# A change to a kernel

A Trainium2 kernel in Tile. Each change is traced through the code before it is run; then its result is given, and at the end why.

## The inputs

From the reference program:

~~~python
D_MODEL = 2048
BATCH = 1
SEQ = 256
DEPTH = 1
N_META = 16
N_HEADS = 8
N_KV_HEADS = 2
HEAD_DIM = 128
ATTN_WIDTH = N_HEADS * HEAD_DIM
KV_WIDTH = N_KV_HEADS * HEAD_DIM
N_IDX_HEADS = 16
IDX_DIM = 64
TOPK_MAX = 256
CONV_WIDTH = D_MODEL // 2
CONV_K = 3
D_FF = 5632
ROPE_THETA = 500000.0
ROT_DIV = 4
Q_BLOCK = 128
EPS = 1e-6
kernel_name = "hybrid_dsa_shortconv_macaron_block"
SPLITS = [ATTN_WIDTH, KV_WIDTH, KV_WIDTH, N_IDX_HEADS * IDX_DIM, IDX_DIM, N_IDX_HEADS,
          CONV_WIDTH, CONV_WIDTH, CONV_WIDTH, D_MODEL, D_MODEL]
IN_COLS = int(sum(SPLITS))
SPLIT_POINTS = [int(v) for v in np.cumsum(SPLITS)[:-1]]
_drawn_inputs = setup_inputs
def setup_inputs(seed: int = 0) -> dict:
    key = jax.random.key(seed)
    ks = jax.random.split(key, 20)
    f32 = jnp.float32
    def w(k, shape, fan_in):
        return jax.random.normal(k, shape, f32) * (fan_in ** -0.5)
    def gain(k, shape):
        return 1.0 + 0.02 * jax.random.normal(k, shape, f32)
    L = DEPTH
    return {
        "x": jax.random.normal(ks[0], (BATCH, SEQ, D_MODEL), f32),
        "meta_tokens": jax.random.normal(ks[1], (N_META, D_MODEL), f32),
        "ffn1_norm_g": gain(ks[2], (L, D_MODEL)),
        "ffn1_w_gate": w(ks[3], (L, D_MODEL, D_FF), D_MODEL),
        "ffn1_w_up": w(ks[4], (L, D_MODEL, D_FF), D_MODEL),
        "ffn1_w_down": w(ks[5], (L, D_FF, D_MODEL), D_FF),
        "mix_norm_g": gain(ks[6], (L, D_MODEL)),
        "w_in": w(ks[7], (L, D_MODEL, IN_COLS), D_MODEL),
        "q_norm_g": gain(ks[8], (L, HEAD_DIM)),
        "k_norm_g": gain(ks[9], (L, HEAD_DIM)),
        "conv_w": w(ks[10], (L, CONV_K, CONV_WIDTH), CONV_K),
        "conv_b": 0.01 * jax.random.normal(ks[11], (L, CONV_WIDTH), f32),
        "w_attn_branch": w(ks[12], (L, ATTN_WIDTH, D_MODEL), ATTN_WIDTH),
        "w_conv_branch": w(ks[13], (L, CONV_WIDTH, D_MODEL), CONV_WIDTH),
        "w_out": w(ks[14], (L, D_MODEL, D_MODEL), D_MODEL),
        "ffn2_norm_g": gain(ks[15], (L, D_MODEL)),
        "ffn2_w_gate": w(ks[16], (L, D_MODEL, D_FF), D_MODEL),
        "ffn2_w_up": w(ks[17], (L, D_MODEL, D_FF), D_MODEL),
        "ffn2_w_down": w(ks[18], (L, D_FF, D_MODEL), D_FF),
    }
def setup_inputs(seed=0):
    import zlib
    import numpy as np
    out = dict(_drawn_inputs(seed))
    spreads = {}
    factors = {'ffn1_norm_g': 4.243,
     'q_norm_g': 84.061,
     'k_norm_g': 27.85,
     'conv_b': 48.138,
     'ffn2_norm_g': 7.819}
    for name, (base, spread) in spreads.items():
        noise = np.random.default_rng([zlib.crc32(name.encode()), seed]).standard_normal(out[name].shape)
        drawn = base * np.exp(spread * noise) if base else spread * noise
        out[name] = __import__('jax').numpy.asarray(drawn.astype(out[name].dtype))
    for name, factor in factors.items():
        out[name] = (out[name] * factor).astype(out[name].dtype)
    return out
~~~

## The kernel

This version passes the check below. Parts that the changes do not touch are left out, as marked.

~~~python
from contextlib import ExitStack
import numpy as np
import concourse.bass as bass
import concourse.tile as tile
from concourse import mybir
from concourse._compat import with_exitstack
F32 = mybir.dt.float32
F32R = mybir.dt.float32r
AF = mybir.ActivationFunctionType
ALU = mybir.AluOpType
AX = mybir.AxisListType
P = 128
D = 2048
KD = D // P
# ... lines 15 to 18 left out
SEQ = 256
META = 16
T = META + SEQ
H = 8
# ... lines 23 to 26 left out
CW = 1024
KC = CW // P
# ... lines 29 to 42 left out
SMALL = 3 * KD + 3 * KC + KC + 2 * HD
# ... lines 44 to 49 left out
WARM = 4, 4, 1
LINE = 64
PITCH = 5 * LINE
LATER = LINE - META
SUB = 1024
# ... lines 55 to 60 stand in the diff
JOBS = 46
LATE_FROM = 4
LATE_EVERY = 6
DOWN_MIXED = {6: (6, 8, 9, 10), 5: (5, 6, 7)}
LAST = 0, 5, 6, 1, 7, 2, 3, 4, 8, 9
RAW = 2048
LAG = dict(
# ... lines 68 to 74 stand in the diff
    return [(i, x) for i in chunks for x in ("ABCD" if i in mixed else "01")]
def down_chunks(g, d):
    return LAST if g and d else range(2 * GROUPS[g])
# ... lines 78 to 83 stand in the diff
        self.loads, self.subs = [], []
        self.raw, self.ready = {}, {}
        self.n_loaded = self.n_split = self.at = 0
        self.blocks, self.waiting, self.steps = [], [], []
        self.first = []
        self.kept, self.done = 0, set()
        self.more, self.turn, self.ahead = [], 0, AHEAD
        self.more_raw, self.n_raw = [], 0
    def add(self, src, n, width, cuts=()):
        per = min(SUB // width, SUB // P)
        g = len(self.loads)
        self.loads.append((src, n * width, cuts))
# ... lines 96 to 116 stand in the diff
                between.pop(0)()
        self.raw[self.n_loaded] = raw
        self.n_loaded += 1
    def load(self, upto, between=(), queues=()):
        between, queues = list(between), list(queues)
        while self.n_loaded < upto:
            self.load_one(between, queues)
    def fill(self):
        while self.n_loaded < min(len(self.loads), self.kept + RAW_BUFS + len(self.more_raw)):
            self.load_one()
# ... lines 127 to 134 stand in the diff
            nc.scalar.activation(hi[:, :n], raw, AF.Copy)
            nc.vector.tensor_sub(lo[:, :n], raw, hi[:, :n].bitcast(F32))
            self.ready[self.n_split] = [
                (hi[:, i * width : (i + 1) * width], lo[:, i * width : (i + 1) * width]) for i in range(kk)
            ]
            self.n_split += 1
            self.done.update(done)
            while self.kept in self.done:
                self.kept += 1
            self.fill()
    def place(self):
        if self.more:
            self.turn = (self.turn + 1) % (SPLIT_BUFS + len(self.more))
            if self.turn < len(self.more):
                return self.more[self.turn]
        return [self.split_pool.tile([P, SUB], F32R, name=n) for n in ("whi", "wlo")]
    def put(self, fn, slot):
        (self.waiting if slot % 2 else self.first).append((self.at + slot // 2, fn))
    def later(self, fn, lag=1, least=0):
        self.waiting.append((max(self.at + lag - 1, least), fn))
    def early(self, fn, lag=1, least=0):
        self.first.append((max(self.at + lag - 1, least), fn))
# ... lines 157 to 161 left out
    def next(self):
        if not self.blocks:
# ... lines 164 to 166 left out
            self.split(self.at + 1 + self.ahead)
# ... lines 168 to 180 left out
def tile_decoder_layer(
# ... lines 182 to 199 left out
    wgu2: bass.AP,
    wd2: bass.AP,
    out: bass.AP,
):
    nc = tc.nc
    const = ctx.enter_context(tc.tile_pool(name="const", bufs=1))
    raw_pool = ctx.enter_context(tc.tile_pool(name="rawp", bufs=RAW_BUFS))
    split_pool = ctx.enter_context(tc.tile_pool(name="splitp", bufs=SPLIT_BUFS))
    tmp = ctx.enter_context(tc.tile_pool(name="tmp", bufs=2))
    psum = ctx.enter_context(tc.tile_pool(name="psum", bufs=MM_BUFS, space=bass.MemoryType.PSUM))
    ctx.enter_context(tc.manual_schedule())
    st = Stream(nc, raw_pool, split_pool)
    def chunks(src, i0, i1, width=P):
        for i in range(i0, i1):
            st.add(src[i], RAW // width, width)
    st.add(wgu1[0], RAW // P, P, (4, 8, 12))
    st.add(wgu1[1], RAW // P, P, (4, 8))
# ... lines 217 to 224 left out
    chunks(wcv, 0, 3 * KC)
    chunks(wgc, 0, KD * 3 // 2, 512)
    chunks(wga, 0, KD * 3 // 2, 512)
    chunks(wo, 0, KD, 512)
    gu = down = 0
    made = []
# ... lines 231 to 241 stand in the diff
            sums = {i: scratch.tile([P, RAW], F32, name=f"sums{down + i}") for i in now}
            made += [(wd2[down + i], x) for i, x in sums.items()]
            for i, name in order(down_chunks(g, d), now):
                st.add_part(name, wd2[down + i], sums.get(i))
# ... lines 246 to 254 left out
    dense = flat[:, : KD * 2 * SEQ].rearrange("p (k i t) -> p k i t", k=KD, i=2)
    beyond = flat[:, KD * 2 * SEQ :].rearrange("p (i c) -> p i c", i=2)
# ... lines 257 to 259 left out
    sums = const.tile([P, 4, 2], F32, name="sums")
# ... lines 261 to 266 left out
    tmp.tile([P, 48], F32, name="fill", bufs=1)
# ... lines 268 to 285 left out
    st.later(tables, 16)
    o = 3 * KD
    gains = [first[:, :KD]] + [small[:, i * KD : (i + 1) * KD] for i in (1, 2)]
    cw = small[:, o : o + 3 * KC].rearrange("p (c k) -> p c k", k=3)
    cb = small[:, o + 3 * KC : o + 4 * KC]
    gq = small[:, o + 4 * KC : o + 4 * KC + HD]
    gk = small[:, o + 4 * KC + HD : o + 4 * KC + 2 * HD]
    def mm_tile(name="mm"):
        return psum.tile([P, 512], F32, name=name, tag="mm")
    def aux_tile(name="aux"):
        return psum.tile([P, 2, 512], F32, name=name, tag="aux", bufs=2)
# ... lines 297 to 303 left out
        nc.tensor.matmul(ps, whi, xhi, start=first, stop=False)
        nc.tensor.matmul(ps, whi, xlo, start=False, stop=False)
# ... lines 306 to 332 left out
    def quads(c, m, x, mixed, chunks, after_mixed, tail=False):
# ... lines 334 to 337 left out
        for i, name in order(chunks, mixed):
# ... lines 339 to 345 left out
            else:
                s1, s2, s3, s4 = (lambda part, q=q, i=i: mixed[i](q, part) for q in range(4))
# ... lines 348 to 353 left out
        at = 0
# ... lines 355 to 377 left out
    def split_into(hi, lo, src):
        nc.scalar.activation(hi, src, AF.Copy)
        nc.vector.tensor_sub(lo, src, hi.bitcast(F32))
    def parts(at):
        return (lambda k, c0=0, c1=T: act[:, k, 0, at + c0 : at + c1]), (
            lambda k, c0=0, c1=T: act[:, k, 1, at + c0 : at + c1]
        )
    def next_act(d, gain, c0, at, by_vector=False):
# ... lines 386 to 393 left out
    def square(d, c0):
        x = h[:, d, c0:]
        to = ssq[d % 2][:, c0:]
        sq = to if d < 2 else tmp.tile([P, T], F32, name="sq")[:, c0:]
        nc.scalar.activation(sq, x, AF.Square)
        if d > 1:
            nc.vector.tensor_add(to, to, sq)
    def rsqrt(dst, src, shape, scale, view=lambda x: x):
        n, m = shape
        v, y, z = (view(tmp.tile([P, T], F32, name=f"rs_{i}", bufs=1)[:n, :m]) for i in "vyz")
        def root():
            nc.vector.tensor_scalar(v, src, scale, EPS, op0=ALU.mult, op1=ALU.add)
            nc.scalar.activation(z, v, AF.Sqrt)
        def inverse():
# ... lines 408 to 411 left out
            nc.vector.tensor_mul(dst, y, z)
        return root, inverse
    def turned(dst, src, rows, cols):
        nc.vector.transpose(dst[rows * 32 : rows * 32 + 32], src[cols * 32 : cols * 32 + 32])
    def norm(row, lag, cols=False):
        box = {}
# ... lines 418 to 434 left out
        st.later(total, lag)
        st.early(across, lag + 1)
        st.later(lambda: box[0][0](), lag + 1)
        st.later(inverse, lag + 2)
    def start_tiles(two, n, xhi, xlo):
        four = [two[i // 2][:, i % 2, :] for i in range(4)]
        for k in range(KD):
            for ps in four:
# ... lines 443 to 465 stand in the diff
        with tc.tile_pool(name="ffn1", bufs=2, reuse_waits="tile") as fp:
            mid = fp.tile([P, FHALF, 2, PITCH], F32R, name="mid", bufs=1)
            i_hi, i_lo = (mid[:, :, i, PITCH - n :] for i in range(2))
            def gate(pg, box):
                box["t"] = fp.tile([P, n], F32, name="t")
                nc.vector.tensor_mul(box["t"], pg[:, :n], R)
            def silu(box):
                box["s"] = fp.tile([P, n], F32, name="s")
                nc.scalar.activation(box["s"], box["t"], AF.Silu)
            def times(pu, box):
                box["v"] = fp.tile([P, n], F32, name="v")
# ... lines 477 to 483 stand in the diff
            for c in range(2):
                for f in range(FHALF):
                    box = {}
                    side = int(c == 0 and f < 2)
                    if side:
                        if f == 0:
                            four = start_tiles(two, n, xhi, xlo)
                        pg, pu = four[2 * f : 2 * f + 2]
# ... lines 492 to 494 left out
                    st.later(lambda pg=pg, box=box: gate(pg, box), 1, least)
                    st.later(lambda box=box: silu(box), 2, least + 1)
                    if not side:
                        fmajor(pu[:, :n], xhi, xlo, KD)
                    st.later(lambda pu=pu, box=box: times(pu, box), 1 + side, least + 1)
                    st.later(lambda f=f, box=box: split_into(i_hi[:, f, :], i_lo[:, f, :], box["v"]), 2 + side, least + 1)
                for d in range(KD):
                    pd = mm_tile("pd")
                    fmajor(pd[:, :n], lambda k: i_hi[:, k, :], lambda k: i_lo[:, k, :], FHALF)
                    st.later(lambda d=d, pd=pd: add_to(h[:, d], pd, 0.5, False))
                    if c == 1:
                        st.later(lambda d=d: (next_act(d, gains[1], 0, LATER), square(d, 0)), 2)
# ... lines 507 to 518 left out
    def move_blocks(x):
        hold = scratch.tile([P, 4, 2, P], F32, name="hold", bufs=2)
        nc.gpsimd.dma_start(hold, x)
        of_quarter = hold.rearrange("(r f) q j c -> q f r (j c)", r=4)
        for q in range(4):
            nc.gpsimd.dma_start(x[q * 32 : q * 32 + 32], of_quarter[q])
    def turned_block(x, f):
        return x[:, :, :, f * 32 : f * 32 + 32].rearrange("p r j b -> p j r b")
    def ffn_tokens():
        with ExitStack() as pools:
            fp = pools.enter_context(tc.tile_pool(name="ffn2", bufs=1, reuse_waits="tile"))
            mid = fp.tile([P, 4 * GROUPS[0], 2, SEQ], F32R, name="mid")
            u = fp.tile([P, 4, 512], F32, name="u")
            order_of = [*FIRST_MIXED, *(i for i in MIXED if i not in FIRST_MIXED)]
            comb = fp.tile([P, 3, 3, 2, P], F32R, name="comb")
            kept = {i: [comb[:, n, q] for q in range(3)] for n, i in enumerate(order_of[:3])}
            written = set()
            def known(key, x):
                assert key in written, key
                return x
            mixed = {
                i: lambda q, part, i=i: known(i, kept[i][q - 1][:, part] if q else halves[:, 2 * i, part, 1])
                for i in MIXED
# ... lines 542 to 544 left out
            st.ahead = AHEAD + len(st.more)
            st.more_raw = [fp.tile([P, RAW], F32, name="raws") for _ in range(MORE_RAW)]
            below = fp.tile([P, min(len(DOWN_MIXED[6]), 3), 3, 2, P], F32R, name="below")
            halves = dense.rearrange("p k i (j t) -> p k i j t", j=2)
# ... lines 549 to 556 left out
            def put(fns, slots):
                for fn, slot in zip(fns, slots, strict=True):
                    st.put(fn, slot)
            def combos(x, i, parts, key):
                y = pool_of_sums()[:, :HALF].rearrange("p (b j t) -> p b j t", b=2, j=2)
                z = pool_of_sums()[:, HALF : 2 * HALF].rearrange("p (q t) -> p q t", q=4)
                x = x[:, 2 * i : 2 * i + 2].bitcast(F32)
                sub, add = nc.vector.tensor_sub, nc.vector.tensor_add
                out = [
                    lambda: add(y, x[:, :, 0], x[:, :, 1]),
                    lambda: add(z[:, 0], y[:, 0, 1], y[:, 1, 1]),
                    lambda: sub(z[:, 1], z[:, 0], y[:, 0, 0]),
                    lambda: sub(z[:, 2], y[:, 0, 0], y[:, 0, 1]),
                    lambda: sub(z[:, 3], y[:, 1, 0], z[:, 1]),
                ]
                q = 0
                for part in parts:
                    n = part.shape[1]
                    out += halves_of(part[:, :, 0], part[:, :, 1], z[:, q : q + n])
                    q += n
                out[-1] = lambda last=out[-1]: (last(), written.add(key))
                return out
            def act_combos(i):
                if i in order_of[:3]:
                    rest = [comb[:, order_of.index(i)]]
                else:
                    kept[i] = [
                        tmp.tile([P, T], F32R, name=f"rs_{n}", bufs=1)[:, : 2 * P].rearrange("p (i t) -> p i t", i=2)
# ... lines 585 to 587 left out
                return combos(halves, i, [halves[:, 2 * i : 2 * i + 1, :, 1], *rest], i)
            spare = []
            extra = fp.tile([P, T], F32R, name="extra")
            def homes(g, n):
                if g or n < 3:
                    return [halves[:, 3 * n : 3 * n + 3, :, 0] if g else below[:, n]]
# ... lines 594 to 597 left out
            def down_combos(g, n, i):
                return combos(middle, i, [middle[:, 2 * i : 2 * i + 1, :, 1], *homes(g, n)], (g, i))
            def down_sum(g, n, i):
                def of(q, part):
                    if not q:
                        return known((g, i), middle[:, 2 * i, part, 1])
                    x = homes(g, n)
                    return known((g, i), x[q - 1][:, 0, part] if len(x) == 3 else x[0][:, q - 1, part])
                return of
            late["x"] = lambda: fp.tile([P, 4, 2, P], F32, name="mt")
            late["done"] = lambda g: written.add(("act", g))
            written.update(("act", g) for g in late["early"])
            root, inverse = rsqrt(rcol[:, 0, :2], sums[:, 0], (P, 2), 1.0 / D)
            def add_up():
                for g in (0, 2):
                    nc.vector.tensor_add(sums[:, g], sums[:, g], sums[:, g + 1])
                nc.vector.tensor_add(sums[:, 0], sums[:, 0], sums[:, 2])
            put((add_up, root, lambda: (inverse(), nc.scalar.activation(rcol[:, 1, :2], rcol[:, 0, :2], AF.Copy, scale=0.5), written.add("rcol"))), LAG["factors"])
            ends = u[:, 0::3]
            def spread(m):
                add = nc.vector.tensor_add
                return (
                    lambda: nc.scalar.activation(u[:, 1], m[1], AF.Copy),
                    lambda: add(u[:, 0], m[6], u[:, 1]),
                    lambda: add(u[:, 2], m[7], u[:, 0]),
                    lambda: add(ends, m[5][:, None, :].to_broadcast([P, 2, 512]), u[:, 0::2]),
                )
# ... lines 625 to 634 left out
            def silu():
                s = gate_of()
                return [
                    lambda j=j: nc.scalar.activation(s[:, j - 1], s[:, j - 1], AF.Silu, scale=known("rcol", rcol[:, 0, j - 1 : j]))
# ... lines 639 to 642 left out
                return [lambda: nc.vector.tensor_mul(s, ends, s)]
            def turn_gated(box):
                s = gate_of()
                def one(j):
                    if j == 0:
# ... lines 648 to 657 stand in the diff
                        lambda x=x, hi=hi, lo=lo: nc.vector.tensor_sub(lo, x(), hi.bitcast(F32)),
                    ]
                return out[::2], out[1::2]
            def split_last(to, m, f, g):
                split_into(to[:, :, 0], to[:, :, 1], m)
                written.update({("mid", g, f, 0), ("mid", g, f, 1)})
            turns = [0]
            def banks():
                sides = []
                for _ in range(2):
                    one, two = mm_tile("one"), mm_tile("two")
                    sides.append((aux_tile("three"), one, two))
# ... lines 670 to 674 left out
            def out_columns(d, j):
                queue = nc.gpsimd if st.n_loaded < len(st.loads) else (nc.sync, nc.scalar)[j - 1]
                queue.dma_start(out[j - 1, :, d * 512 : (d + 1) * 512], ht[d][:, j - 1])
            def half_to(to, x, j):
                scale = known("rcol", rcol[:, 1, j - 1 : j])
                nc.vector.scalar_tensor_tensor(to, x, scale, to, op0=ALU.mult, op1=ALU.add)
            def halves_to(to, x):
                for j in (1, 2):
                    half_to(to[:, j - 1], x[:, j - 1], j)
            def gather_down(d, x, c, last):
                if not last:
                    return [lambda: halves_to(ht[d], x)] + [
                        lambda j=j: half_to(ht[d + 1][:, j - 1], c[j, 1], j) for j in (1, 2)
                    ]
                def one(j, q):
# ... lines 690 to 695 stand in the diff
                    (st.waiting if at % 2 else st.first).append((base + at // 2, fn))
            for g, n in enumerate(GROUPS):
                for f in range(n):
                    box = {}
                    x, c, m = banks()
                    if f == g == 0:
                        for i, *slots in zip(order_of, LAG["act_combos"], LAG["act_split"]):
                            if i in order_of[3:]:
                                st.put(lambda i=i, slots=slots, base=st.at: put_last(i, slots, base), LAG["factors"][-1] + 1)
# ... lines 705 to 713 stand in the diff
                    to = mid[:, 4 * f : 4 * f + 4]
# ... lines 715 to 722 stand in the diff
                    else:
                        put(times(), LAG["last_times"])
                        def turn(r, box=box):
                            if r == 0:
                                box["m"] = fp.tile([P, 4, SEQ], F32, name="mt")
                            turn_columns(box["m"], gate_of(), r)
                        put([lambda r=r: turn(r) for r in range(4)], LAG["last_turn"])
                        st.put(lambda to=to, box=box, f=f, g=g: split_last(to, box["m"], f, g), LAG["last_split"])
                def middle_tokens(k, j, part, g=g):
                    return known(("mid", g, k // 4, j - 1), mid[:, k, part, (j - 1) * P : j * P])
                for q, (i, *slots) in enumerate(zip(DOWN_MIXED[n], LAG["below"], LAG["below_split"])):
                    fns = down_combos(g, q, i)
                    first = fns[0]
                    fns[0] = lambda first=first, i=i, g=g: ([known(("mid", g, i // 2, j), 0) for j in range(2)], first())
                    put(fns, 5 * (slots[0],) + (len(fns) - 5) * (slots[1],))
                for d in (0, 2):
                    x, c, m = banks()
                    every = (*DOWN_MIXED[n], *LAST_MORE)
                    now = {i: down_sum(g, every.index(i), i) for i in down_mixed(g, d)}
                    if g and d:
                        for i, *slots in zip(LAST_MORE, LAG["late_below"], LAG["late_split"]):
                            put(down_combos(g, every.index(i), i), 5 * (slots[0],) + 4 * (slots[1],))
                    def after(m=m, d=d):
                        put(spread(m), LAG["spread"])
                        put([lambda q=q: halves_to(ht[d + q], ends if q else u[:, 1:3]) for q in range(2)], LAG["half"])
                    quads(c, m, middle_tokens, now, down_chunks(g, d), after, g and d)
                    put(gather_down(d, x, c, g == 1), LAG["drain"] if not g else 4 * (0,))
# ... lines 750 to 760 left out
    for d in range(KD):
        st.later(lambda d=d: square(d, 0), 5 + d * 7 // KD)
    ffn_features()
    late = {}
    with ExitStack() as mix:
        a_hi, a_lo = parts(LATER)
        mp = mix.enter_context(tc.tile_pool(name="mix", bufs=1, reuse_waits="tile"))
        small_pool = mix.enter_context(ExitStack())
# ... lines 769 to 777 stand in the diff
        keys = mp.tile([P, 3 * (META + T) + BOTH], F32, name="keys", tag="keys")
        kall = keys[:, : 3 * (META + T)].rearrange("p (g t) -> p g t", g=3)
        acc = keys[:, 3 * (META + T) :]
        zk = [mp.tile([P, G * HD + (NKW if j else HD)], F32, name=f"zk{j}") for j in range(3)]
        steps = st.steps
        def squares(ss, z, nh):
            for i in range(nh):
                junk = mw.tile([P, HD], F32, name="junk", bufs=1)[: z.shape[0]]
                nc.scalar.activation(junk, z[:, i, :], AF.Square, accum_out=ss[:, i : i + 1])
        def scaled(z, rr, nh, gain):
            for i in range(nh):
                nc.scalar.activation(z[:, i, :], z[:, i, :], AF.Copy, scale=rr[:, i : i + 1])
            nc.vector.tensor_mul(z, z, gain[:, None, :].to_broadcast([z.shape[0], nh, HD]))
        def rotation(z, j, rows, nh, half, at):
            cs = rope[:rows, j, at : at + half][:, None, :].to_broadcast([rows, nh, half])
            sn = rope[:rows, j, at + half : at + 2 * half][:, None, :].to_broadcast([rows, nh, half])
            x1, x2 = z[:, :, :half], z[:, :, half : 2 * half]
            t = mw.tile([P, 4, P], F32, name="rot", tag="rot", bufs=1)
            w = [t[:rows, i, : nh * half].rearrange("p (h d) -> p h d", d=half) for i in range(4)]
            def products():
                nc.vector.tensor_mul(w[0], x1, cs)
                nc.vector.tensor_mul(w[1], x2, sn)
                nc.vector.tensor_mul(w[2], x2, cs)
                nc.vector.tensor_mul(w[3], x1, sn)
            def sums():
                nc.vector.tensor_sub(x1, w[0], w[1])
                nc.vector.tensor_add(x2, w[2], w[3])
            return products, sums
# ... lines 806 to 808 left out
        def take(dst, ps, j):
            n = TT[j][1]
            nc.scalar.activation(dst[:n], ps, AF.Copy, scale=rcol[:n, j, :1])
# ... lines 812 to 816 left out
        def visit(*fns):
            return lambda: [fn() for fn in fns]
        def keep(i, ps, rows):
            if i % 3 == 0:
                zf[i // 3] = soft_tile("zf").rearrange("p a t -> p (a t)")[:, : 3 * T].rearrange("p (i t) -> p i t", i=3)
            to = zf[i // 3][:rows, i % 3, :]
            if i < 3:
                nc.scalar.activation(to, ps[:rows, :T], AF.Copy)
            else:
                nc.vector.tensor_mul(to, ps[:, :T], R)
        for i, rows in enumerate((HD, HD, NKW, HD, HD)):
            ps = mm_tile("pkv")
            fmajor(ps[:rows, :T], a_hi, a_lo, KD)
            st.later(lambda i=i, ps=ps, rows=rows: keep(i, ps, rows))
        def kv_turn(j):
            px = aux_tile("pkv")
            for i, rows in enumerate((HD, HD, NKW, HD, HD)):
# ... lines 834 to 838 left out
            st.later(
# ... lines 840 to 844 left out
        def few_turn():
            for q in range(4):
                n = 3 if q < DI // 32 else 2
                to = zk[0].rearrange("p (i c b) -> p c i b", c=4, b=32)[:, q, :n]
                turned(to, zf[0][:, :n, :32], 0, q)
                to = vt[2].rearrange("p (i c b) -> p c i b", c=4, b=32)[:, q]
# ... lines 851 to 905 left out
        def turn(dst, j):
            px = aux_tile("pqt")
            for c in range(8):
                nc.tensor.transpose(
                    px[:, c // 4, c % 4 * P : (c % 4 + 1) * P], zz[j - 1][:, c * P : (c + 1) * P], ident
                )
            st.later(
                lambda: nc.scalar.activation(
                    dst[:, :, (j - 1) * P : j * P], px.rearrange("p a (c t) -> p (a c) t", t=P), AF.Copy
                )
            )
# ... lines 917 to 919 left out
        def qi_steps():
            steps.extend([qi_prep, nothing, visit(*[lambda j=j: turn(qiT, j) for j in (1, 2)]), nothing])
            for g in (0, 2, 4, 6):
                steps.extend([visit(*[lambda g=g, i=i: index(g + i, 1 + i) for i in range(2)]), nothing])
            steps.extend(lambda i=i: top(1, i) for i in range(8))
        st.later(qi_steps)
        def pair_of(px):
            return px[:, :, :BOTH]
        def index(p, lag):
# ... lines 929 to 938 left out
            def after():
                r = soft_tile("relu")
                nc.scalar.activation(r, pair_of(px), AF.Relu)
                for a in range(2):
                    hh = 2 * p + a
                    for j in (1, 2):
                        x = acc[:, SIDE[j]]
                        nc.vector.scalar_tensor_tensor(
                            x, r[:, a, SIDE[j]], zk[j][:, 2 * HD + DI + hh : 2 * HD + DI + hh + 1],
                            cbias[:, SIDE[j]] if hh == 0 else x, op0=ALU.mult, op1=ALU.add,
                        )
            st.later(after, lag)
# ... lines 951 to 955 left out
        def mask():
            a = soft_tile("mask")[:, 0]
            nc.vector.tensor_scalar(a, acc, GONE_CUT, NEG, op0=ALU.is_gt, op1=ALU.mult)
            c = SIDE[2].start
            for to, at, n in ((0, 0, c), (c, c + SEQ, META), (c + META, c, SEQ)):
                nc.vector.tensor_tensor(
                    acc[:, to : to + n], a[:, at : at + n], cbias[:, at : at + n], op=ALU.min
                )
        pw, pT = {}, {}
        def scores(p, lag):
            px = aux_tile("psc")
            for a in range(2):
                hh = 2 * p + a
                for j in (1, 2):
# ... lines 970 to 976 stand in the diff
                    )
            def after():
                s = pw[p] = soft_tile("soft")
                nc.vector.scalar_tensor_tensor(
# ... lines 981 to 998 left out
                st.later(power)
                st.early(share, 3)
            st.later(after, lag)
        def p_turn(p):
# ... lines 1003 to 1005 left out
            for a in range(2):
                for i, at in enumerate((0, c, c + P)):
                    nc.tensor.transpose(px[:, a, i * P : (i + 1) * P], s[:, a, at : at + P], ident)
                nc.tensor.transpose(px[: 2 * META, a, 3 * P :], s[:, a, c - 2 * META : c], ident)
            def after():
                tx = mp.tile([P, 2, 2, SEQ], F32, name=f"pTx{p}", tag=f"zz{p % 2}")
# ... lines 1012 to 1014 left out
                nc.scalar.activation(tx[:, :, 0, :], px[:, :, :SEQ], AF.Copy)
                nc.scalar.activation(tx[:, :, 1, P:], px[:, :, SEQ : SEQ + P], AF.Copy)
# ... lines 1017 to 1019 left out
            st.later(after)
        def values(p0):
            px = aux_tile("ppv")
            for i in range(2):
                p = p0 + i
                tx, tm = pT.pop(p)
                g = 2 * p // (H // G)
                cols = slice(g * HD, (g + 1) * HD)
                ph = px[:, i].rearrange("p (a t) -> p a t", a=2)
                nc.tensor.matmul(ph, vt[0][:, cols], tx[:, :, 0, :], start=True, stop=False)
                nc.tensor.matmul(ph[:, :, TAIL:], vt[1][:, cols], tx[:, :, 1, TAIL:], start=False, stop=False)
# ... lines 1031 to 1036 stand in the diff
            for j in (1, 2):
                z = heads(j, P, H)
                prep += [
                    lambda z=z, j=j: scaled(z, hrr[:, H * (j - 1) : H * j], H, gq),
                    *rotation(z, j, P, H, HD // 8, 0),
                ]
            new = [lambda j=j: squares(hss[:, H * (j - 1) : H * j], heads(j, P, H), H) for j in (1, 2)]
            new += [lambda: h_norm(2 * H)] + [nothing] * max(left - 3, 1)
# ... lines 1045 to 1051 stand in the diff
                new += [
                    visit(lambda p=p: scores(p, 1), lambda p=p: scores(p + 1, 2)), nothing, nothing, nothing, nothing,
                    visit(lambda p=p: p_turn(p), lambda p=p: p_turn(p + 1)), nothing,
                    lambda p=p: values(p), nothing,
                ]
            steps[:] = new
        for i in range(2):
            pq = {j: mm_tile(f"pq{j}") for j in (1, 2)}
            tokens(pq, act_tokens, KD)
            for j in (1, 2):
                st.later(lambda i=i, j=j, ps=pq[j]: take(zz[j - 1][:, i * 512 : (i + 1) * 512], ps, j))
        st.later(q_steps)
        CV0 = META - 2
        NV = SEQ + 2
# ... lines 1066 to 1068 left out
        def conv_x(px):
            t = mw.tile([P, 2, NV], F32, name="cx", bufs=1)
# ... lines 1071 to 1074 left out
        def conv_first(c, t):
            y = mw.tile([P, SEQ], F32, name="cy")
            nc.scalar.activation(
                y, t[:, 1, :SEQ], AF.Identity, scale=cw[:, c, 0:1], bias=cb[:, c : c + 1]
            )
            return y
        def conv_rest(c, t, y):
            for i in (1, 2):
                nc.vector.scalar_tensor_tensor(
                    y, t[:, 1, i : i + SEQ], cw[:, c, i : i + 1], y, op0=ALU.mult, op1=ALU.add
                )
            nc.gpsimd.tensor_mul(y, y, R[:, META:])
        def conv_b(c, pb, y):
# ... lines 1088 to 1095 stand in the diff
            fmajor(px[:, :NV], *wide, KD)
            st.later(lambda px=px, box=box: box.update(x=conv_x(px)))
            fmajor(pcg[:, :NV], *wide, KD)
            st.later(lambda pcg=pcg, box=box: conv_c(pcg, box["x"]))
            st.later(lambda c=c, box=box: box.update(y=conv_first(c, box["x"])), 2)
            st.later(lambda c=c, box=box: conv_rest(c, box["x"], box["y"]), 2)
            paired(pb, narrow, KD)
            st.later(lambda c=c, pb=pb, box=box: conv_b(c, pb, box["y"]))
        while steps:
            steps.pop(0)()
            st.flush()
        jobs = []
        def jobs_pool():
# ... lines 1109 to 1116 stand in the diff
            sg = mp.tile([P, 2, 512], F32, name="sg", tag="vts")
            for j in (1, 2):
                nc.scalar.activation(sg[:, j - 1], pgt[j], AF.Sigmoid, scale=rcol[:, j, :1])
            return sg
        def conv_merge(g, pbr, sg):
            for j in (1, 2):
                nc.vector.tensor_mul(m[g // 2][:, g % 2, j - 1], pbr[j], sg[:, j - 1])
        places = [("c0",), ("c1",), ("zz0", "zz1"), ("tA",)]
        def attn_merge(g, pbr, sg):
# ... lines 1126 to 1128 left out
            mt = mp.tile([P, 4, SEQ], F32, name="mt", tag="keys")
            per = 2 if g == 3 else 1
            for r in range(4):
                st.later(lambda r=r: turn_columns(mt, sg, r), 2 + r // per)
            st.later(lambda: to_ms(g, mt), 2 + 4 // per)
        def to_ms(g, mt):
            tags = places[g]
            n = 4 // len(tags)
            for i, tag in enumerate(tags):
                t = mp.tile([P, n, 2, SEQ], F32R, name=f"ms{4 * g + n * i}", tag=tag)
                split_into(t[:, :, 0], t[:, :, 1], mt[:, n * i : n * (i + 1)])
                ms.update({4 * g + n * i + k: t[:, k] for k in range(n)})
        def conv_out(k, j, part):
            return cs[k // 4][:, k % 4, part, (j - 1) * P : j * P]
        def attn_out(k, j, part):
            return ys[:, k, part, (j - 1) * P : j * P]
        spare = mp.tile([P, 2, 512], F32, name="spare", tag="zz0")
        def turn_h(g, r, q):
            src = h[:, 4 * g : 4 * g + 4, META:].rearrange("p f (j r b) -> p r j f b", j=2, r=4)[:, r]
            dst = (ht[g] if g else spare).rearrange("p j (f q b) -> p q j f b", f=4, q=4)[:, q]
            turned(dst, src, r, q)
        for g in range(4):
            for r in range(4):
                for q in (0, 2):
                    steps.append(lambda g=g, r=r, q=q: (turn_h(g, r, q), turn_h(g, r, q + 1)))
        steps.append(lambda: nc.scalar.activation(ht[0], spare, AF.Copy))
        for branch, merge in ((conv_out, conv_merge), (attn_out, attn_merge)):
            for g in range(4):
# ... lines 1157 to 1159 left out
                st.later(lambda pgt=pgt, box=box: box.update(s=gate(pgt)))
                pbr = {j: mm_tile(f"pbr{j}") for j in (1, 2)}
                tokens(pbr, branch, KC)
                st.later(lambda g=g, pbr=pbr, box=box, merge=merge: merge(g, pbr, box["s"]))
        def add_out(g, po, box):
            for j in (1, 2):
                nc.vector.tensor_add(ht[g][:, j - 1], po[j], ht[g][:, j - 1])
            for j in (1, 2):
                junk = late["junk"]()
                nc.scalar.activation(junk, ht[g][:, j - 1], AF.Square, accum_out=sums[:, g, j - 1 : j])
        late["junk"] = lambda: mp.tile([P, 512], F32, name="junk", tag="vts")
        late["x"] = lambda: mp.tile([P, 4, 2, P], F32, name="mx", tag="keys")
# ... lines 1172 to 1176 left out
        late["done"] = late["early"].add
        def to_act(g, x):
            late["done"](g)
# ... lines 1180 to 1245 left out
def _layout(x, meta_tokens, ffn1_norm_g, ffn1_w_gate, ffn1_w_up, ffn1_w_down, mix_norm_g, w_in, q_norm_g,
            k_norm_g, conv_w, conv_b, w_attn_branch, w_conv_branch, w_out, ffn2_norm_g, ffn2_w_gate,
            ffn2_w_up, ffn2_w_down):
    hh = np.concatenate([meta_tokens, x[0]], 0)
    hh = hh.T.reshape(KD, P, T).transpose(1, 0, 2).reshape(P, -1)
# ... lines 1251 to 1270 left out
    at = np.concatenate([[0], np.cumsum(widths)])
# ... lines 1272 to 1282 left out
def kernel(**inputs):
# ... lines 1284 to 1288 left out
    for name in _INS:
        x = np.ascontiguousarray(laid[name])
        arrays[f"in_{name}_dram"] = x
        args.append(nc.dram_tensor(f"in_{name}_dram", x.shape, mybir.dt.from_np(x.dtype), kind="ExternalInput").ap())
    args.append(nc.dram_tensor("out_0_dram", (SEQ // P, P, D), F32, kind="ExternalOutput").ap())
# ... lines 1294 to 1298 left out
~~~

## The check

Each version is built for the chip and then run in the instruction-level simulator with its race detector on. The run must end, and the outputs must be finite and agree with the reference within bounds. A version can fail by a data race, a semaphore race, a deadlock, NaN or inf, wrong values, a read of memory that it has not written, or a refusal by the build. The simulator fills memory that was never written with NaN and refuses most reads of bytes that still belong to an earlier tile. Tile gives a tile its slot at its first write; tiles of one tag take their slots in the order in which the code first writes them, while other ready work may be reordered; a deadlock over slots is found when the kernel is built.

## Change 1, to the kernel above

~~~diff
--- before.py
+++ after.py
@@ -55,6 +55,11 @@
 HALF = 512
 MIXED = 1, 3, 5, 6
 FIRST_MIXED = 5,
+FIFTH = 4
+CHUNKS = 0, 1, 3, 2, 4, 5, 6, 7
+MID_JOBS = 10
+MID_FROM = 3
+MID_EVERY = 5
 LAST_MORE = 3, 4
 JOBS_FROM = 24
 JOBS_EVERY = 5
@@ -68,7 +73,7 @@
     spread=(0, 0, 1, 1), gather=(0, 0, 0), silu=(1, 1), times=(1,), turn=(1, 1), move=4, hi=(28, 33),
     lo=(28, 33), last_times=(1,), last_turn=(5, 5, 8, 10), last_split=12, half=(3, 3), drain=(2, 4, 3),
     act_combos=(4, 12, 19, 32), factors=(7, 10, 12), out=(1, 1, 5, 17), act_split=(9, 14, 25, 33),
-    below=(12, 17, 22, 30, 34), below_split=(15, 20, 30, 34, 35), late_below=(19, 31),
+    below=(12, 17, 22, 30, 34), below_split=(15, 20, 30, 34, 35), fifth=(5, 5, 7, 7, 9, 11, 11, 13, 13), late_below=(19, 31),
     late_split=(22, 34),
 )
 def order(chunks, mixed):
@@ -78,6 +83,8 @@
 def down_mixed(g, d):
     mixed = (*DOWN_MIXED[GROUPS[g]], *(LAST_MORE if g and d else ()))
     return [i for i in down_chunks(g, d) if i in mixed]
+def every_second(x):
+    return x.rearrange("p (a b c) -> p a b c", a=2, b=2)[:, :, 0]
 class Stream:
     def __init__(self, nc, raw_pool, split_pool):
         self.nc, self.raw_pool, self.split_pool = nc, raw_pool, split_pool
@@ -96,21 +103,35 @@
         at = [0, *cuts, n] if cuts else [*range(0, n, per), n]
         for a, b in zip(at, at[1:]):
             view = lambda a=a, b=b: self.raw[g][:, a * width : b * width]
-            self.subs.append((view, b - a, width, (g,) if b == n else ()))
-    def add_part(self, name, src, made=None):
+            self.subs.append((view, b - a, width, (g,) if b == n else (), None))
+    def add_part(self, name, src, made=None, half=False):
         def load(x):
-            self.loads.append((x, x.shape[1], ()))
+            self.loads.append((x, x.shape[1], ()) if len(x.shape) == 2 else (x, 0, ()))
             return len(self.loads) - 1
         if name in "0A":
             self.own = load(src if name == "0" else src[:, HALF:]), name == "A" and load(made)
-        g = self.own[name in "CD"]
+        own, g = self.own[0], self.own[name in "CD"]
         a, b = {"0": (0, 2), "1": (2, 4), "A": (0, 2), "B": (2, 3), "C": (0, 2), "D": (2, 4)}[name]
-        self.subs.append((lambda: self.raw[g][:, a * HALF : b * HALF], b - a, HALF, (g,) if name in "1BD" else ()))
+        done, ahead = (g,) if name in "1BD" else (), None
+        if half and name in "BC":
+            done = (own,) if name == "C" else ()
+            sums = self.own[1]
+            def ahead():
+                x, y = self.raw[own], self.raw[sums]
+                b11, b21, s2, s3, s4 = x[:, :HALF], x[:, 2 * HALF : 3 * HALF], *(y[:, i * HALF : (i + 1) * HALF] for i in (1, 2, 3))
+                if name == "B":
+                    self.nc.vector.tensor_add(s2, s3, b11)
+                else:
+                    self.nc.vector.tensor_sub(s4, b21, s2)
+        self.subs.append((lambda: self.raw[g][:, a * HALF : b * HALF], b - a, HALF, done, ahead))
     def load_one(self, between=(), queues=()):
         src, n, cuts = self.loads[self.n_loaded]
         self.n_raw = (self.n_raw + 1) % (RAW_BUFS + len(self.more_raw))
         raw = self.more_raw[0] if self.more_raw and not self.n_raw else self.raw_pool.tile([P, RAW], F32, name="raw")
         at = [0, *(c * P for c in cuts), n]
+        if not n:
+            self.nc.sync.dma_start(every_second(raw), src)
+            at = []
         for a, b in zip(at, at[1:]):
             (queues.pop(0) if queues else self.nc.sync).dma_start(raw[:, a:b], src[:, a:b])
             if between:
@@ -127,8 +148,10 @@
     def split(self, upto):
         nc = self.nc
         while self.n_split < min(upto, len(self.subs)):
-            view, kk, width, done = self.subs[self.n_split]
+            view, kk, width, done, ahead = self.subs[self.n_split]
             self.fill()
+            if ahead:
+                ahead()
             raw = view()
             n = kk * width
             hi, lo = self.place()
@@ -231,11 +254,13 @@
     scratch = ctx.enter_context(tc.tile_pool(name="scratch", bufs=1, space=bass.MemoryType.DRAM))
     for g, n in enumerate(GROUPS):
         for f in range(n):
-            now = MIXED if gu else FIRST_MIXED
-            sums = {i: scratch.tile([P, RAW], F32, name=f"made{gu + i}") for i in now}
+            now = [i for i in CHUNKS if i in (*MIXED, FIFTH)] if gu else FIRST_MIXED
+            sums = {
+                i: scratch.tile([P, 2, HALF] if i == FIFTH else [P, RAW], F32, name=f"made{gu + i}") for i in now
+            }
             made += [(wgu2[gu + i], x) for i, x in sums.items()]
-            for i, name in order(range(8), now):
-                st.add_part(name, wgu2[gu + i], sums.get(i))
+            for i, name in order(CHUNKS, now):
+                st.add_part(name, wgu2[gu + i], sums.get(i), i == FIFTH)
             gu += 8
         for d in (0, 2):
             now = down_mixed(g, d)
@@ -443,23 +468,27 @@
                 whi, wlo = st.next()
                 mac(ps[:, :n], whi, wlo, xhi(k), xlo(k), k == 0, k == KD - 1)
         return four
-    def job(pool, bufs, src, to, at, every, touch):
+    def job(place, src, to, at, every, touch):
         box = {}
+        half = len(to.shape) == 3
         def load():
-            box["x"] = pool[0].tile([P, RAW], F32, name="made", bufs=bufs)
+            box["x"] = place()
             if touch:
                 nc.vector.tensor_copy(box["x"][:, :1], ones[:, :1])
-            nc.gpsimd.dma_start(box["x"], src)
+            if half:
+                nc.gpsimd.dma_start(box["x"][:, : 3 * HALF], src[:, : 3 * HALF])
+            else:
+                nc.gpsimd.dma_start(box["x"], src)
         def sums(n):
             b12, b11, b22, b21 = (box["x"][:, i * HALF : (i + 1) * HALF] for i in range(4))
-            to, a, b, op = (
+            dst, a, b, op = (
                 (b22, b22, b12, "sub"), (b12, b12, b11, "sub"), (b11, b22, b11, "add"), (b21, b21, b11, "sub")
             )[n]
-            getattr(nc.vector, f"tensor_{op}")(to, a, b)
+            getattr(nc.vector, f"tensor_{op}")(dst, a, b)
         st.later(load, 1, at)
-        for n in range(4):
+        for n in range(2 if half else 4):
             st.later(lambda n=n: sums(n), 1, at + every + n)
-        st.later(lambda: nc.gpsimd.dma_start(to, box["x"]), 1, at + every + 4)
+        st.later(lambda: nc.gpsimd.dma_start(to, every_second(box["x"]) if half else box["x"]), 1, at + every + 4)
     def ffn_features():
         n = T
         xhi, xlo = parts(LATER)
@@ -477,7 +506,10 @@
                 nc.vector.tensor_mul(box["v"], pu[:, :n], R)
                 nc.vector.tensor_mul(box["v"], box["v"], box["s"])
             for i, (src, to) in enumerate(made[:JOBS]):
-                job([fp], 3, src, to, st.at + JOBS_FROM + i * JOBS_EVERY - 1, JOBS_EVERY, i < 3)
+                job(
+                    lambda: fp.tile([P, RAW], F32, name="made", bufs=3), src, to,
+                    st.at + JOBS_FROM + i * JOBS_EVERY - 1, JOBS_EVERY, i < 3,
+                )
             two = [aux_tile(f"start{i}") for i in range(2)]
             norm(two[0][:, :, T : T + T // 2], 13)
             least = st.at + 14
@@ -648,10 +680,10 @@
                         box["x"] = fp.tile([P, 4, 2, P], F32, name="mt")
                     turn_block(box["x"], s, j)
                 return [lambda j=j: one(j) for j in range(2)]
-            def split_blocks(to, box):
+            def split_blocks(to):
                 out = []
                 for j in range(2):
-                    x = lambda j=j: box["x"][:, :, j].rearrange("p r (f b) -> p f r b", f=4)
+                    x = lambda j=j: moved[:, :, j].rearrange("p r (f b) -> p f r b", f=4)
                     hi, lo = (to[:, :, i, j * P : (j + 1) * P].rearrange("p f (r b) -> p f r b", r=4) for i in range(2))
                     out += [
                         lambda x=x, hi=hi: nc.scalar.activation(hi, x(), AF.Copy),
@@ -690,6 +722,15 @@
                     half_to(ht[d + q][:, j - 1], c[j, q], j)
                     out_columns(d + q, j)
                 return [lambda j=j, q=q: one(j, q) for q in (0, 1) for j in (1, 2)]
+            flat_below = below.rearrange("p n q i t -> p (n q i t)")
+            four = flat_below[:, : 8 * P].rearrange("p (q i t) -> p q i t", q=4, i=2)
+            moved = flat_below[:, 8 * P : 16 * P].bitcast(F32).rearrange("p (r j c) -> p r j c", r=4, j=2)
+            def fifth(q, part):
+                return known("fifth", four[:, q, part])
+            def move_straight(x):
+                for q in range(4):
+                    for r in range(4):
+                        nc.gpsimd.dma_start(moved[q * 32 : q * 32 + 32, r], x[r * 32 : r * 32 + 32, q])
             def put_last(i, slots, base):
                 fns = act_combos(i)
                 for fn, at in zip(fns, 5 * (slots[0],) + 8 * (slots[1],), strict=True):
@@ -705,9 +746,14 @@
                             else:
                                 put(act_combos(i), 5 * (slots[0],) + 4 * (slots[1],))
                     now = {i: mixed[i] for i in (MIXED if f or g else FIRST_MIXED)}
+                    if f or g:
+                        now[FIFTH] = fifth
+                    if f == 1 - g:
+                        written.discard("fifth")
+                        put(combos(halves, FIFTH, [four[:, :1], four[:, 1:]], "fifth"), LAG["fifth"])
                     quads(
                         c, m, lambda k, j, part: known(("act", k // 4), dense[:, k, part, (j - 1) * P : j * P]), now,
-                        range(8), lambda m=m: put(spread(m), LAG["spread"]),
+                        CHUNKS, lambda m=m: put(spread(m), LAG["spread"]),
                     )
                     put(gather(x, c), LAG["gather"])
                     put(silu(), LAG["silu"])
@@ -715,8 +761,8 @@
                     if f < n - 1:
                         put(times(), LAG["times"])
                         put(turn_gated(box), LAG["turn"])
-                        st.put(lambda box=box: move_blocks(box["x"]), LAG["move"])
-                        his, los = split_blocks(to, box)
+                        st.put(lambda box=box: move_straight(box["x"]), LAG["move"])
+                        his, los = split_blocks(to)
                         for j in range(2):
                             st.put(his[j], LAG["hi"][j])
                             st.put(lambda lo=los[j], f=f, g=g, j=j: (lo(), written.add(("mid", g, f, j))), LAG["lo"][j])
@@ -769,9 +815,13 @@
         mw = small_pool.enter_context(tc.tile_pool(name="mixw", bufs=2, reuse_waits="tile"))
         zz = [mp.tile([P, 1024], F32, name=f"zz{j}", tag=f"zz{j}") for j in range(2)]
         qiT = mp.tile([P, 8, SEQ], F32, name="qiT", tag="tA")
-        qT = mp.tile([P, H, SEQ], F32, name="qT", tag="tB")
+        placed = {}
         ys = mp.tile([P, H, 2, SEQ], F32R, name="ys")
-        cs = [mp.tile([P, KC // 2, 2, SEQ], F32R, name=f"cs{i}", tag=f"c{i}") for i in range(2)]
+        for i, (src, to) in enumerate(made[JOBS : JOBS + MID_JOBS]):
+            job(
+                lambda i=i: mp.tile([P, RAW], F32, name="made", tag=("tB", "c1")[i % 2 if i < 8 else 1]), src, to,
+                st.at + MID_FROM + (i + max(i - 7, 0)) * MID_EVERY, MID_EVERY, i < 2,
+            )
         vts = mp.tile([P, 4, G * HD], F32, name="vts", tag="vts")
         vt = [vts[:, j] for j in range(3)]
         nc.gpsimd.memset(vt[2], 0.0)
@@ -970,7 +1020,7 @@
                     at = META * (2 - j)
                     nc.tensor.matmul(
                         px[:, a, SIDE[j]],
-                        qT[:, hh, (j - 1) * P : j * P],
+                        placed["qT"][:, hh, (j - 1) * P : j * P],
                         kall[:, hh // (H // G), at : at + SEEN[j]],
                         start=True,
                         stop=True,
@@ -1031,6 +1081,8 @@
                 nc.tensor.matmul(ph[:, :, P + TAIL :], vt[2][:, cols], tm, start=False, stop=True)
                 to = ys[:, 2 * p : 2 * p + 2]
                 st.later(lambda to=to, ph=ph: split_into(to[:, :, 0, :], to[:, :, 1, :], ph), 1 + i)
+        def place_q():
+            placed["qT"] = mp.tile([P, H, SEQ], F32, name="qT", tag="tB")
         def q_steps():
             left = len(steps)
             prep = []
@@ -1045,7 +1097,9 @@
             tops = [lambda i=i: top(2, i) for i in range(8)]
             new += [prep[0], tops[0], prep[1], tops[1], visit(prep[2], tops[2])]
             new += [prep[3], tops[3], prep[4], tops[4], visit(prep[5], tops[5]), tops[6]]
-            new += [visit(*[lambda j=j: turn(qT, j) for j in (1, 2)]), tops[7], mask]
+            new += [visit(
+                place_q, *[lambda j=j: turn(placed["qT"], j) for j in (1, 2)]
+            ), tops[7], mask]
             for i in range(left):
                 new[i] = visit(steps[i], new[i])
             for p in (0, 2):
@@ -1088,8 +1142,11 @@
             t = mw.tile([P, SEQ], F32, name="t", tag="cy")
             joined(t, pb)
             nc.vector.tensor_mul(y, t, y)
+            if c % 4 == 0:
+                cs.append(mp.tile([P, KC // 2, 2, SEQ], F32R, name=f"cs{c // 4}", tag=f"c{c // 4}"))
             to = cs[c // 4][:, c % 4]
             split_into(to[:, 0, :], to[:, 1, :], y)
+        cs = []
         for c in range(KC):
             box = {}
             px, pcg, pb = mm_tile("pxc"), mm_tile("pcg"), mm_tile("pb")
@@ -1109,8 +1166,11 @@
             small_pool.close()
             jobs.append(mix.enter_context(tc.tile_pool(name="jobs", bufs=2, reuse_waits="tile")))
         st.later(jobs_pool, 3)
-        for i, (src, to) in enumerate(made[JOBS:]):
-            job(jobs, 2, src, to, st.at + LATE_FROM + i * LATE_EVERY, LATE_EVERY, i < 2)
+        for i, (src, to) in enumerate(made[JOBS + MID_JOBS :]):
+            job(
+                lambda: jobs[0].tile([P, RAW], F32, name="made", bufs=2), src, to,
+                st.at + LATE_FROM + i * LATE_EVERY, LATE_EVERY, i < 2,
+            )
         m = [mp.tile([P, 2, 2, 512], F32, name=f"m{i}", tag=t) for i, t in enumerate(("tA", "tB"))]
         ms = {}
         def gate(pgt):
~~~

### Trace

1. Hunks in order.
   - New constants: FIFTH=4, a CHUNKS order, MID_* pacing, `LAG["fifth"]` (9 slots).
   - `every_second` takes blocks 0 and 2 of four 512-column blocks.
   - Subs carry a fifth field `ahead`; `add_part` gains `half`; `load_one` gains a strided load; `split` calls `ahead`.
   - Scratch for chunk 4 becomes `[P, 2, HALF]`.
   - `job` takes `place` and a half form.
   - `split_blocks` reads `moved`, a view in `below`; `four` is another. `move_straight` replaces `move_blocks` in the gated path.
   - The fifth combos are put at `f == 1 - g`.
   - Mid jobs take tags tB and c1; qT and cs are placed later; late jobs start at JOBS+MID_JOBS.

2. Half job arithmetic. The blocks are b12, b11, b22, b21, and only the first three are loaded. Trip n=0 gives block 2 = b22-b12. Trip n=1 gives block 0 = b12-b11. Neither reads block 3. `every_second` on `(a=2, b=2)` picks blocks 0 and 2, shape [P,2,512], which matches the scratch tile. The full job would add T2 = (b22-b12)+b11 and T4 = b21-T2.

3. Is the missing half rebuilt correctly, from written bytes? `own` loads `src[:, HALF:]`, so its blocks are b11, b22, b21. At B, `tensor_add(s2, s3, b11)` writes block 1 of the sums buffer: (b22-b12)+b11, equal to T2. At C, `tensor_sub(s4, b21, s2)` writes block 3, equal to T4. C then reads blocks 0–1 and D blocks 2–3. Each of the four is written first, two by the load and two by VectorE. All operands are F32 in SBUF, legal for VectorE.

4. Is `self.raw[sums]` present at B, and is `own` still held at C? Subs are split in order, so at B every load before `own` is done and `kept` equals `own`. `self.fill()` loads up to `kept + RAW_BUFS + len(more_raw)`, which reaches `own+1` if two or more buffers exist; RAW_BUFS itself is left out. Half B gives `done=()`, C gives `(own,)`, and D gives `(sums,)`. `own` is therefore not refilled before C's subtraction is traced, since `done.update` follows the split. The n=0 load skips the ordinary loop through `at = []`; `zip([], [])` is empty.

5. Count of made tiles. Eleven f trips occur (groups 6 and 5). The first makes 1, the other ten 5 each: 51. Down adds 4+4+3+5=16, total 67. Jobs: 46, then 10, then 11 late, which is the earlier late count (57-46). The mid jobs cover indices 46–55. Indices 34–58 are group 1's gate/up weights, so their loads come in ffn2, after these stores.

6. Tags tB and c1. Tile sizes: made 2048 words, qT 8*256=2048, cs1 4*2*256=2048, so the slots do not grow. Load offsets are 3+5i for i<8, then 48 and 58. The store comes 9 steps after the load. The same tag recurs every 10 steps (i=0 at 3, i=2 at 13; c1 at 38, 48, 58), so a store is traced before the next tile of its tag. The last tB store is about +42 (i=6); the last c1 store about +67 (i=9).

7. Could qT or cs1 be traced before those, producing a slot cycle? Key/value takes 5*16/8=10 subs; each pair of 512-wide projections takes 2*16/2=16. If the order is kv, index queries, queries, q_steps begins near +42. `place_q` then sits at least about 14 steps into `new`, after +42. Conv takes 6 subs per c. c=4's `conv_b`, which now creates cs1, comes after 42+30=72, past 67. The margin is about five. The unseen lines holding the chunk list limit this count, but no printed line shows a crossing. `cs=[]` is bound before any `conv_b` runs; c=0 and c=4 append in order, so `cs[c // 4]` exists.

8. Layout of `below`. It has 3*3*2*128=2304 words. `four` takes 0–1023 and `moved` 1024–2047; they are disjoint and inside. `move_straight` writes `moved[q*32+f, r] = x[r*32+f, q]`. The old code, through `hold` rearranged `(r f) q j c -> q f r (j c)`, gave the same permutation. Its 16 DMAs cover all four q and all four r, so `moved` is fully written.

9. Is `below` reused while still live? The down combos of group 0 write `below[:, 0..2]` only after the last f's quads. In that trip chunk 4's matmuls are already traced. The last `moved` readers (slot 33, +16) lie inside that trip's quads: three plain chunks at 2 plus five mixed at 4 are 26 subs. The combos follow, and Tile orders WAR through the tile history. In group 1, f=0 `written.discard("fifth")` forces a rewrite, traced after both down quads of group 0 have read `below`.

10. Is "fifth" ready in time? The last slot is 13, so +6. Under CHUNKS, chunk 4 follows 0 (2 subs), 1 (4), 3 (4), 2 (2): sub 12. The key is written before `known` asks. `combos` yields 5+2+2=9 lambdas, if each part gives activation and subtraction, matching the nine slots under `strict=True`.

11. Does the second use in group 1 see intact activations? The other mixed chunks overwrite `halves[:, 2*i, :, 1]`. Chunk 4 writes `four` instead, leaving its dense source whole. Group 1's `homes` overwrite halves only in the later down phase. In f=0 of group 0 chunk 4 is plain and reads dense. Chunk 3 now comes at sub 6 of f=1, while its combos finish at +12 of f=0, which has 18 subs; known.

12. `pool_of_sums` is left out, so its use beside the fifth combos cannot be checked. Stream and compute use the same `order(CHUNKS, now)`, so weights match operands.

13. The riskiest new access is the shared use of `below` by `four`, `moved` and the down combos. The traced order in step 9 and `written.discard("fifth")` close it. The tightest pacing is cs1 on c1, +72 against +67. No fault follows from printed lines, so the forecast is a pass, with remaining risk in slots over tags and the unseen helper.

Verdict before the run: it passes the check (chance of passing: 75 in 100).

### Result

The version passed the check. It also gave the right result on a Trainium2 chip.

## Why change 1 passed

A near version deadlocked:

~~~text
DeadlockException: Deadlock detected!
Tile made_9859 (needed by I-9860, InstDMACopy from kernel.py::481) is waiting for a slot of tag 'c1' of pool 'mix' (bufs=1); all of that tag's slots are held by made_9716.
Tile raw_10051 (needed by I-10052, InstDMACopy from kernel.py::136) is waiting for a slot of tag 'raw' (without tag= or offset=, a tile's tag is its name) of pool 'rawp' (bufs=3); all of that tag's slots are held by raw_10001, raw_9885, raw_9944.
[cut]
~~~

From that version to this one:

~~~diff
--- before.py
+++ after.py
@@ -820,6 +820,6 @@
         for i, (src, to) in enumerate(made[JOBS : JOBS + MID_JOBS]):
             job(
-                lambda i=i: mp.tile([P, RAW], F32, name="made", tag=("tB", "c1")[i % 2 if i < 6 else 1]), src, to,
-                st.at + MID_FROM + i * MID_EVERY, MID_EVERY, i < 2,
+                lambda i=i: mp.tile([P, RAW], F32, name="made", tag=("tB", "c1")[i % 2 if i < 8 else 1]), src, to,
+                st.at + MID_FROM + (i + max(i - 7, 0)) * MID_EVERY, MID_EVERY, i < 2,
             )
         vts = mp.tile([P, 4, G * HD], F32, name="vts", tag="vts")
~~~

The easiest place to break was the reuse of the one slot behind `tag="c1"` and the one behind `tag="tB"`. In `job` the load is put at `at` and the store at `at + every + 4`. With `MID_EVERY` 5, a tile is held for nine steps, so loads on one tag must lie at least nine steps apart.

Here tB loads at +3, +13, +23, +33 and c1 at +8, +18, +28, +38, +48, +58. The spacing is ten everywhere, kept by `i % 2 if i < 8 else 1` together with `i + max(i - 7, 0)`.

The near version sent i = 6 to c1 at +33, while i = 5 took c1 at +28 and stores only at +37. Load and store are both `nc.gpsimd.dma_start`. The kernel is traced under `tc.manual_schedule()`, where each engine issues its instructions in the order written, so the waiting load stands in front of the store that would free its slot. The message names a `made` tile waiting for c1, held by another `made`. That these are i = 6 and i = 5 is likely: the names do not say, but +33 is the first overlap. The stuck `raw` tile is likely a consequence.

The rule comes from the code's step numbers, its `tc.manual_schedule()` and the message.

The trace in hindsight. The forecast was right. Step 6 decided it: "The store comes 9 steps after the load" and "the same tag recurs every 10 steps", which is exactly the distance the near version broke.

Step 13 is false in "The tightest pacing is cs1 on c1, +72 against +67": that gap is five, while step 6's own reuse gap is ten against nine, one step.

Step 7 rests on the left-out chunk order, step 10 on the left-out `halves_of`, and step 12 leaves `pool_of_sums` open. The pass settles these for this build. Step 4's doubt over `RAW_BUFS` is settled by the near message, which prints bufs=3 for `rawp`.

To carry over. When staged copies share a one-slot tag and their loads and stores are issued in order on one queue, list load and store steps per tag and check that each store precedes the tag's next load, especially where the tag pattern changes.
